# A change to a kernel

A Trainium2 kernel in raw Bass. Each change is traced through the code before it is run; then its result is given, and at the end why.

## The inputs

From the reference program:

~~~python
D_MODEL = 1024
BATCH = 1
SEQ = 512
DEPTH = 1
N_META = 16
ATT_HEADS = 4
ATT_HEAD_DIM = 64
ATT_V_DIM = 2 * ATT_HEAD_DIM
REC_HEADS = 4
REC_DK = 128
REC_DV = 128
ATT_WIDTH = ATT_HEADS * ATT_V_DIM
REC_WIDTH = REC_HEADS * REC_DV
MIX_WIDTH = ATT_WIDTH + REC_WIDTH
COL_SIZES = (
    ATT_HEADS * 2 * ATT_HEAD_DIM,
    ATT_HEADS * 2 * ATT_HEAD_DIM,
    ATT_WIDTH,
    REC_HEADS * REC_DK,
    REC_HEADS * REC_DK,
    REC_WIDTH,
    REC_WIDTH,
)
IN_COLS = sum(COL_SIZES)
SPLIT_POINTS = tuple(int(v) for v in np.cumsum(COL_SIZES)[:-1])
Q_BLOCK = 128
REC_CHUNK = 64
ROPE_THETA = 10000.0
PEER_HEADS = 8
PEER_QUERY_DIM = 256
N_KEYS = 128
N_EXPERTS = N_KEYS * N_KEYS
PEER_TOPK = 16
PEER_BLOCK = 128
EPS = 1e-6
EXPAND = 2
D_MIX = EXPAND * D_MODEL
D_SSD = D_MIX // 2
D_MLA = D_MIX - D_SSD
SSD_HEAD_DIM = 64
SSD_HEADS = D_SSD // SSD_HEAD_DIM
SSD_GROUPS = 2
SSD_HPG = SSD_HEADS // SSD_GROUPS
SSD_STATE = 128
CONV_WIDTH = 4
CHUNK = 128
MLA_HEADS = 8
D_FF = 2816
def setup_inputs(seed=0):
    out = dict(first_inputs(seed))
    for name, value in second_inputs(seed + 1).items():
        if name != "x":
            out[name + "_2"] = value
    return out
def setup_inputs(seed=0):
    import zlib
    import numpy as np
    out = dict(_drawn_inputs(seed))
    spreads = {}
    factors = {'rec_norm_w': 3.631,
     'diff_lambda_k2': 6.195,
     'diff_subln_w': 2.832,
     'final_norm_w': 2.75,
     'norm_ffn1_2': 2.745,
     'conv_b_2': 7.426,
     'd_skip_2': 28.158,
     'ssd_norm_w_2': 9.423,
     'q_norm_w_2': 8.0,
     'kv_norm_w_2': 3.312,
     'mla_norm_w_2': 9.015,
     'norm_ffn2_2': 3.38}
    for name, (base, spread) in spreads.items():
        noise = np.random.default_rng([zlib.crc32(name.encode()), seed]).standard_normal(out[name].shape)
        drawn = base * np.exp(spread * noise) if base else spread * noise
        out[name] = __import__('jax').numpy.asarray(drawn.astype(out[name].dtype))
    for name, factor in factors.items():
        out[name] = (out[name] * factor).astype(out[name].dtype)
    return out
~~~

## The kernel

This version passes the check below. Parts that the changes do not touch are left out, as marked.

~~~python
import math
from contextlib import ExitStack
import concourse.bass as bass
import numpy as np
from concourse import mybir
F32 = mybir.dt.float32
F32R = mybir.dt.float32r
U32 = mybir.dt.uint32
I32 = mybir.dt.int32
ALU = mybir.AluOpType
ACT = mybir.ActivationFunctionType
AX = mybir.AxisListType
P = 128
D = 1024
KC = D // P
T = 512
TT = T // P
NM = 16
NT = NM + T
HALF = NT // 2
BANK = 512
# ... lines 22 to 24 left out
AH, AHD, AV = 4, 64, 128
# ... lines 26 to 28 left out
PH, TOPK, NK = 8, 16, 128
# ... lines 30 to 34 left out
MH, NOPE, ROPE, MV = 8, 64, 32, 128
QKD = NOPE + ROPE
# ... lines 37 to 39 left out
        self.engine, self.semaphore, self.count, self.base = engine, semaphore, start, 0
    def link(self, instruction):
        self.count += 1
        instruction.then_inc(self.semaphore, 1)
        self.engine.wait_ge(self.semaphore, self.base + self.count)
class Core:
    def __init__(self, nc, ctx):
        self.nc, self.ctx, self.steps, self.sems = nc, ctx, {}, {}
    def sem(self, name):
        if name not in self.sems:
            self.sems[name] = [self.nc.alloc_semaphore(name=numbered(name)), 0]
        return self.sems[name][0]
# ... lines 52 to 55 left out
    def chain(self, engine, name):
        if name not in self.steps:
            self.steps[name] = Chain(engine, self.sem(name), 0)
        self.steps[name].engine = engine
        return self.steps[name]
class Signal:
    def __init__(self, core, name):
        self.core, self.name, self.handle = core, name, core.sem(name)
# ... lines 64 to 67 left out
        self.core.sems[self.name][1] = self.base + n
# ... lines 69 to 72 left out
def sbuf(nc, ctx, name, shape, dtype=F32):
    return ctx.enter_context(nc.sbuf_tensor(numbered(name), shape, dtype))
def psum(nc, ctx, name, shape):
    return ctx.enter_context(nc.psum_tensor(numbered(name), shape, F32))
# ... lines 77 to 84 left out
def norm_to_features(core, x, ident, feat, scale, bias=None, meta=None, rstd_out=None):
# ... lines 86 to 88 left out
    with ExitStack() as ctx:
# ... lines 90 to 92 left out
        diag = sbuf(nc, ctx, "norm_diag", [P, TT + 1, P])
# ... lines 94 to 105 left out
        def _(act):
            act.wait_ge(ss_clear.handle, ss_clear.at(1))
            for n, t in enumerate(range(SUMS_ACT)):
                if n:
                    act.wait_ge(sq_done.handle, sq_done.at(n))
                src, rows = tiles[t]
# ... lines 112 to 115 left out
            for f in range(KC):
                act.wait_ge(whole.handle, whole.at(f + 1))
                act.activation(feat.high[:, f, first:first + T], full[:, f % 4, :], ACT.Copy).then_inc(high.handle, 1)
        @block.vector
        def _(dve):
# ... lines 121 to 123 left out
            for n, t in enumerate(range(SUMS_ACT, n_tiles)):
                if n:
                    dve.wait_ge(sq_dve.handle, sq_dve.at(n))
                src, rows = tiles[t]
                dve.tensor_tensor_reduce(out=sq[0:rows, 1, :], in0=src, in1=src, scale=1.0, scalar=0.0, op0=ALU.mult,
                                         op1=ALU.add, accum_out=ss[0:rows, t:t + 1]).then_inc(sq_dve.handle, 1)
# ... lines 130 to 132 left out
            dve.reciprocal(rstd[:, 0:n_tiles], rstd[:, 0:n_tiles]).then_inc(ms_ready.handle, 1)
# ... lines 134 to 164 left out
        def _(pe):
            pe.wait_ge(diag_ready.handle, diag_ready.at(1))
            for f in range(KC):
                if f == 7:
                    pe.wait_ge(whole.handle, whole.at(1))
                for t in range(TT):
                    last = pe.matmul(banks[f % 7][:, t * P:(t + 1) * P], x[:, t, f * P:(f + 1) * P], diag[:, t, :],
                                     start=True, stop=True)
                last.then_inc(turned.handle, 1)
            if meta is not None:
                for f in range(KC):
                    last = pe.matmul(mbank[:, f * NM:(f + 1) * NM], meta[:, f * P:(f + 1) * P], diag[0:NM, TT, 0:NM],
# ... lines 177 to 181 left out
def load_first(core, t, dram):
    nc = core.nc
    with ExitStack() as ctx:
        loaded = core.sem("loaded")
# ... lines 186 to 190 left out
        dots, exps = core.sem("small_dots"), core.sem("small_exps")
        block = ctx.enter_context(nc.Block())
        n_loads = 12
        c_in = core.sem("c_in")
        @block.sync
        def _(sp):
            sp.dma_start(t.c_col[:, :], dram["c_2"]).then_inc(c_in, 16)
            sp.dma_start(t.meta[:, :], dram["meta_tokens"]).then_inc(loaded, 16)
            sp.dma_start(t.x[:, :, :], dram["x"].rearrange("o (t p) d -> p (o t) d", p=P)).then_inc(loaded, 16)
            sp.dma_start(t.ident[:, :], dram["ident"]).then_inc(loaded, 16)
# ... lines 201 to 203 left out
            for n, name in enumerate(("diff_lambda_q1", "diff_lambda_k1", "diff_lambda_q2", "diff_lambda_k2")):
                sp.dma_start(lam_in[:, n, :], dram[name].broadcast_to([P, AHD])).then_inc(loaded, 16)
            sp.dma_start(t.mixed_scale[:, 0:AH], dram["diff_subln_w"]).then_inc(loaded, 16)
            sp.dma_start(t.mixed_scale[:, AH:AH + RH], dram["rec_norm_w"]).then_inc(loaded, 16)
        @block.vector
        def _(dve):
            chain = core.chain(dve, "dve_step")
            dve.wait_ge(loaded, 16 * n_loads)
            for n in range(2):
                last = dve.tensor_tensor_reduce(out=lam_junk[:, n, :], in0=lam_in[:, 2 * n, :], in1=lam_in[:, 2 * n + 1, :],
                                                scale=1.0, scalar=0.0, op0=ALU.mult, op1=ALU.add,
                                                accum_out=lam_e[:, n:n + 1])
# ... lines 216 to 219 left out
            chain.link(dve.tensor_scalar(t.mixed_scale[:, 0:AH], t.mixed_scale[:, 0:AH], 1.0 - LAM0, None, ALU.mult))
            dve.wait_ge(exps, 2)
            chain.link(dve.tensor_tensor(t.neg_lam[:, :], lam_e[:, 1:2], lam_e[:, 0:1], ALU.subtract))
            chain.link(dve.tensor_scalar(t.neg_lam[:, :], t.neg_lam[:, :], -LAM0, None, ALU.add))
            chain.link(dve.tensor_tensor(lb_top[:, :], lb_in[:, 0, :], lb_in[:, 1, :], ALU.add))
            chain.link(dve.reciprocal(lb_top[:, :], lb_top[:, :]))
# ... lines 226 to 228 left out
        def _(act):
            act.wait_ge(c_in, 16)
            act.activation(t.c_col[:, :], t.c_col[:, :], ACT.Silu)
            act.wait_ge(dots, 1)
            act.activation(lam_e[:, :], lam_e[:, :], ACT.Exp).then_inc(exps, 1)
            act.activation(lb_in[:, :, :], lb_in[:, :, :], ACT.Exp).then_inc(exps, 1)
# ... lines 235 to 240 left out
def token_slabs(source, ranges, first, width=BANK):
    return [Slab(source[:, k:k + 2, :], True, ranges, list(range(first, first + len(ranges))), k, width)
            for k in range(0, KC, 2)]
def project(core, feat, slabs, moves, beside=None, beside_dve=None, before_moves=None, beside_act=None):
    nc = core.nc
    RAW, RING, BANKS = 3, 2, 8
    N = len(slabs)
    with ExitStack() as ctx:
        w_raw = sbuf(nc, ctx, "proj_raw", [P, RAW, D])
        w = Parts(core, ctx, "proj_w", [P, RING, D])
        banks = [psum(nc, ctx, f"proj_bank{i}", [P, BANK]) for i in range(BANKS)]
# ... lines 252 to 260 left out
        def _(sp):
            for n, slab in enumerate(slabs):
# ... lines 263 to 267 left out
        def _(pe):
            for n, slab in enumerate(slabs):
# ... lines 270 to 291 left out
        def _(act):
            def weights_high(n):
# ... lines 294 to 297 left out
                act.activation(w.high[:, n % RING, 0:taken(slab)], w_raw[:, n % RAW, 0:taken(slab)], ACT.Copy)\
# ... lines 299 to 302 left out
            for n, slab in enumerate(slabs):
                act.wait_ge(used.handle, used.at(n + 1))
                if n + 2 < N:
# ... lines 306 to 308 left out
                for e in (slab.outs if not slab.wide or slab.k0 == KC - 2 else []):
# ... lines 310 to 312 left out
                    for i, (dst, rows, cols) in enumerate(moves[e]):
                        last = act.activation(dst, banks[e % BANKS][rows, cols], ACT.Copy)
                    last.then_inc(moved.handle, 1)
                if beside_act is not None:
                    beside_act(act, n)
            out_done.total = closed
        @block.vector
        def _(dve):
            for n, slab in enumerate(slabs):
                dve.wait_ge(high.handle, high.at(n + 1))
                dve.tensor_tensor(w.low[:, n % RING, 0:taken(slab)], w_raw[:, n % RAW, 0:taken(slab)],
                                  w.high[:, n % RING, 0:taken(slab)].bitcast(F32), ALU.subtract).then_inc(low.handle, 1)
                if beside_dve is not None:
                    beside_dve(dve, n, moved)
        if beside is not None:
            beside(block)
        for i, ring in enumerate(w_in):
            ring.used(16 * len(range(i, N, RAW)))
# ... lines 331 to 338 stand in the diff
    for b in range(FBL):
        slabs.append(feature_slab(dram["w_in_f"], b, halves, len(moves)))
        moves += [[(t.fm[:, b, at:at + n], slice(0, P), slice(0, n))] for at, n in halves]
    for c in range(3):
        ranges = tiles + ([(0, P)] if c < 2 else [])
        slabs += token_slabs(dram["w_in_t"][c], ranges, len(moves))
        moves += [[(t.tm[:, c, tile, :], slice(0, P), slice(0, BANK))] for tile in range(TT)]
# ... lines 346 to 353 stand in the diff
        def beside(block):
            @block.gpsimd
            def _(pool):
                pool.memset(t.ada_acc[:, :], 0.0).then_inc(acc_clear, 1)
# ... lines 358 to 378 stand in the diff
    nc = core.nc
    with ExitStack() as ctx:
        turn = sbuf(nc, ctx, "turn", [P, P])
        cos = sbuf(nc, ctx, "cos", [P, NT])
        sin = sbuf(nc, ctx, "sin", [P, NT])
        swung = sbuf(nc, ctx, "swung", [P, 2, NT])
        bank = [psum(nc, ctx, f"rot_bank{i}", [P, 2, BANK]) for i in range(2)]
        tables, turned, swung_done = [core.sem(f"rope_{n}") for n in ("tables", "turned", "swung")]
        block = ctx.enter_context(nc.Block())
        @block.sync
        def _(sp):
            sp.dma_start(turn[:, :], dram["rope_turn"]).then_inc(tables, 16)
            sp.dma_start(cos[:, :], dram["rope_cos"]).then_inc(tables, 16)
            sp.dma_start(sin[:, :], dram["rope_sin"]).then_inc(tables, 16)
        @block.tensor
        def _(pe):
            pe.wait_ge(tables, 48)
            for b in range(2 * AH):
                if b >= 2:
                    pe.wait_ge(swung_done, b - 1)
                for half in range(2):
                    last = pe.matmul(bank[b % 2][:, half, 0:HALF], turn[:, :], t.fm[:, b, half * HALF:(half + 1) * HALF],
                                     start=True, stop=True)
                last.then_inc(turned, 1)
        @block.vector
        def _(dve):
            chain = core.chain(dve, "dve_step")
            for b in range(2 * AH):
                dve.wait_ge(turned, b + 1)
                dve.tensor_tensor(swung[:, b % 2, :].rearrange("p (a n) -> p a n", a=2), bank[b % 2][:, :, 0:HALF],
                                  sin[:, :].rearrange("p (a n) -> p a n", a=2), ALU.mult).then_inc(swung_done, 1)
                chain.link(dve.tensor_tensor(t.fm[:, b, :], t.fm[:, b, :], cos[:, :], ALU.mult))
                dve.wait_ge(swung_done, b + 1)
                chain.link(dve.tensor_tensor(t.fm[:, b, :], t.fm[:, b, :], swung[:, b % 2, :], ALU.add))
def first_attention(core, t, dram):
# ... lines 414 to 434 stand in the diff
        @block.tensor
# ... lines 436 to 455 stand in the diff
            def sums(u):
                h, i = units[u]
                pe.wait_ge(turned_moved, 2 * u + 2)
# ... lines 459 to 537 stand in the diff
    GATES = ((2, 0.5), (5, 1.0), (8, 0.5))
    Q, K = 2 * AH, 2 * AH + RH
    HALVES = [64, 32, 16, 8, 4, 2, 1]
    LV = len(HALVES)
    XR, BR = 3, 3
    W = RH * RK
    with ExitStack() as ctx:
        cum = sbuf(nc, ctx, "cum", [P, RH, NT])
        keep = sbuf(nc, ctx, "keep", [P, NT])
        row_i = sbuf(nc, ctx, "row_i", [P, P], I32)
        col_i = sbuf(nc, ctx, "col_i", [P, P], I32)
        apart_i = sbuf(nc, ctx, "apart_i", [P, P], I32)
        apart = sbuf(nc, ctx, "apart", [P, P])
        inside = sbuf(nc, ctx, "inside", [P, LV + 1, P])
        qe = sbuf(nc, ctx, "qe", [P, RH, NT])
        kd = sbuf(nc, ctx, "kd", [P, RH, NT])
        e_last = sbuf(nc, ctx, "e_last", [P, RH, TT - 1])
        xl = sbuf(nc, ctx, "xl", [P, XR, RH, T])
        pairs = t.fm[:, 0:TT, 0:W].rearrange("p n (h s) -> p n h s", s=P)
        keys = sbuf(nc, ctx, "keys_t", [P, 2, W])
        state = t.fm[:, TT:2 * TT, 0:W].rearrange("p m (h v) -> p m h v", v=RK)
        ones = sbuf(nc, ctx, "ones", [P, P])
        norm_w = sbuf(nc, ctx, "norm_w", [P, 3, KC])
        cols = psum(nc, ctx, "mod_cols", [P, 3, 2, KC])
        gate_bank = [psum(nc, ctx, f"mod_gate{i}", [P, BANK]) for i in range(2)]
        k_bank = psum(nc, ctx, "k_bank", [P, W])
        s_bank = psum(nc, ctx, "s_bank", [P, W])
        l_bank = [psum(nc, ctx, f"l_bank{i}", [P, RH, P]) for i in range(BR)]
        norms_in, ones_ready, cols_done, gates_done, gates_moved = [
            core.sem(f"mod_{n}") for n in ("norms_in", "ones", "cols", "gates", "gates_moved")]
        counted, apart_ready, told_apart, masks, sigmoids, gated, logs, cum_done, decays, exps, keys_ready = [
            core.sem(f"gla_{n}") for n in ("counted", "apart_ready", "told_apart", "masks", "sigmoids", "gated", "logs",
                                           "cum", "decays", "exps", "keys_ready")]
        diffs, halves_exp, xl_ready, l_done, l_moved = [
            core.sem(f"gla_{n}") for n in ("diffs", "halves_exp", "xl_ready", "l_done", "l_moved")]
        k_turned, k_moved, s_summed, s_ready, o_summed, o_moved = [
            core.sem(f"scan_{n}") for n in ("k_turned", "k_moved", "s_summed", "s_ready", "o_summed", "o_moved")]
        block = ctx.enter_context(nc.Block())
        q, k = t.fm[:, Q:Q + RH, :], t.fm[:, K:K + RH, :]
        def span(m):
            return slice(0, NM) if m == 0 else slice(NM + (m - 1) * P, NM + m * P)
        def size(m):
            return NM if m == 0 else P
        def values(m):
            return t.tm_meta[:, 1, :] if m == 0 else t.tm[:, 1, m - 1, :]
        def side(ap, b, upper):
            return ap.rearrange("p h (m w u) -> p h m w u", w=2, u=b)[:, :, :, int(upper), :]
        def real(ap):
            return ap[:, :, NM:NT]
# ... lines 587 to 597 left out
        def _(act):
# ... lines 599 to 603 left out
            act.activation(qe[:, :, :], cum[:, :, :], ACT.Exp).then_inc(exps, 1)
            act.activation(e_last[:, :, :], cum[:, :, NM + P - 1:NM + 3 * P:P], ACT.Exp).then_inc(exps, 1)
            act.wait_ge(decays, 1)
            act.activation(kd[:, :, :], kd[:, :, :], ACT.Exp).then_inc(exps, 1)
            def halves(lv):
                act.wait_ge(diffs, lv + 1)
                act.activation(xl[:, lv % XR, :, :], xl[:, lv % XR, :, :], ACT.Exp).then_inc(halves_exp, 1)
            def move_gate(u):
                act.wait_ge(gates_done, u + 1)
                act.activation(t.gate[:, u // 2, (u % 2) * BANK:(u % 2 + 1) * BANK], gate_bank[u % 2][:, :], ACT.Copy,
                               scale=GATES[u // 2][1]).then_inc(gates_moved, 1)
            def move_keys(m):
# ... lines 616 to 618 left out
                act.activation(keys[0:size(m), m % 2, :], k_bank[0:size(m), :], ACT.Copy).then_inc(k_moved, 1)
# ... lines 620 to 629 left out
            for n in range(TT):
                act.wait_ge(o_summed, n + 1)
                act.activation(t.rec[:, n, :], gate_bank[n % 2][:, :], ACT.Copy).then_inc(o_moved, 1)
        @block.vector
        def _(dve):
# ... lines 635 to 637 left out
            chain.link(dve.memset(keep[:, NM:NT:P], 0.0))
# ... lines 639 to 641 left out
            for h in range(RH):
                last = dve.tensor_scalar(t.fm[:, K + h, :], t.fm[:, K + h, :], t.one_lb[:, h:h + 1], t.lb[:, h:h + 1],
# ... lines 644 to 656 left out
            dve.tensor_tensor(kd[:, :, 0:NM], cum[:, :, NM - 1:NM].broadcast_to([P, RH, NM]), cum[:, :, 0:NM], ALU.subtract)
# ... lines 658 to 717 left out
        def _(pe):
# ... lines 719 to 761 left out
            def outputs(n):
                pe.wait_ge(l_moved, LV * TT + n + 1)
                pe.wait_ge(s_ready, n + 1)
                if n >= 2:
                    pe.wait_ge(o_moved, n - 1)
                else:
                    pe.wait_ge(gates_moved, 6)
                for h in range(RH):
                    w = slice(h * RK, (h + 1) * RK)
                    out = gate_bank[n % 2][:, w]
                    pe.matmul(out, pairs[:, n, h, :], values(n + 1)[:, w], start=True, stop=False)
                    last = pe.matmul(out, qe[:, h, span(n + 1)], state[:, n, h, :], start=False, stop=True)
                last.then_inc(o_summed, 1)
# ... lines 775 to 790 left out
def first_merge(core, t, dram):
    nc = core.nc
    with ExitStack() as ctx:
# ... lines 794 to 798 left out
        w_loaded = [core.sem(f"w_out_in{i}") for i in range(2)]
        squared, ms_ready, rstd_ready, gates, scaled, turned, moved, out_done, out_used = [
            core.sem(f"merge_{n}") for n in ("squared", "ms", "rstd", "gates", "scaled", "turned", "moved", "out_done", "out_used")]
        sums = core.sem("merge_sums")
        block = ctx.enter_context(nc.Block())
        def half(tile, part):
# ... lines 805 to 810 left out
        def _(act):
            for tile in range(TT):
                if tile >= 2:
                    act.wait_ge(sums, tile - 1)
# ... lines 815 to 817 left out
            act.activation(t.tm[:, 2, :, :], t.tm[:, 2, :, :], ACT.Silu).then_inc(gates, 1)
            act.wait_ge(ms_ready, 1)
            act.activation(ss[:, :, :], ss[:, :, :], ACT.Sqrt).then_inc(rstd_ready, 1)
            for f in range(KC):
                act.wait_ge(turned, f + 1)
                act.activation(feat[:, f, :], banks[f][:, :], ACT.Copy, scale=t.mixed_scale[:, f:f + 1]).then_inc(moved, 1)
        @block.vector
        def _(dve):
            chain = core.chain(dve, "dve_step")
            for tile in range(TT):
                dve.wait_ge(squared, 2 * tile + 2)
                dve.tensor_reduce(ss[:, tile, :], sq[:, tile % 2, :].rearrange("p (h v) -> p h v", v=P), AX.X, ALU.add)\
                   .then_inc(sums, 1)
            dve.wait_ge(sums, TT)
            chain.link(dve.tensor_scalar(ss[:, :, :], ss[:, :, :], 1.0 / P, EPS, ALU.mult, ALU.add))
            dve.reciprocal(ss[:, :, :], ss[:, :, :]).then_inc(ms_ready, 1)
# ... lines 834 to 852 left out
        def _(pe):
            pe.wait_ge(scaled, 2 * TT)
            for f in range(KC):
                for tile in range(TT):
                    src = half(tile, f // 4)[:, (f % 4) * P:(f % 4 + 1) * P]
# ... lines 858 to 868 left out
def norm_rows(core, t, w_dram, src, dst):
    nc = core.nc
    with ExitStack() as ctx:
# ... lines 872 to 890 left out
        def _(dve):
# ... lines 892 to 894 left out
            dve.reciprocal(ss[:, :], ss[:, :]).then_inc(ms_ready.handle, 1)
# ... lines 896 to 902 left out
def peer_queries(core, t, dram, feat, query, keys, hidden, rstd, scores_pad):
    slabs = [feature_slab(dram["peer_w_query"], b, [(0, T)], b) for b in range(2 * PH)]
    with ExitStack() as ctx:
        w = sbuf(core.nc, ctx, "ffn_norm_row", [P, D])
        loads = core.sem("peer_loads")
# ... lines 908 to 922 left out
def peer_scores(core, t, dram, query, keys, scores):
    nc = core.nc
    QB = 2 * PH
    with ExitStack() as ctx:
        sbank = [psum(nc, ctx, f"sbank{i}", [P, TT, NK]) for i in range(4)]
        s_done, s_moved, s_moved_act = [core.sem(f"peer_{n}") for n in ("s_done", "s_moved", "s_moved_act")]
# ... lines 929 to 939 left out
        def _(dve):
            for b in range(0, QB, 2):
                dve.wait_ge(s_done, b + 1)
                dve.tensor_copy(scores[:, :, b, :], sbank[b % 4][:, :, :]).then_inc(s_moved, 1)
        @block.scalar
        def _(act):
            for b in range(1, QB, 2):
                act.wait_ge(s_done, b + 1)
                act.activation(scores[:, :, b, :], sbank[b % 4][:, :, :], ACT.Copy).then_inc(s_moved_act, 1)
def peer_experts(core, t, dram, hidden, scores):
    nc = core.nc
    RING, UNITS, AHEAD = 8, TT * PH, 2
    SETS = AHEAD + 1
    with ExitStack() as ctx:
        rows = sbuf(nc, ctx, "rows", [P, RING, 2 * D])
        hid = sbuf(nc, ctx, "hid", [P, 3, RING])
        diag = sbuf(nc, ctx, "diag", [P, RING, P])
# ... lines 957 to 973 left out
        step_in = core.sem("step16_in")
        got = [core.sem(f"rows_in{i}") for i in range(RING)]
        routed, logits, exped, gated = [core.sem(f"peer_{n}") for n in ("routed", "logits", "exped", "gated")]
        dotted, diag_ready, slot_free, added = [core.sem(f"peer_{n}") for n in ("dotted", "diag_ready", "slot_free", "added")]
# ... lines 978 to 993 left out
        def _(dve):
# ... lines 995 to 1072 left out
            for unit in range(UNITS):
                tile = unit // PH
                steps = route(unit + AHEAD) if unit + AHEAD < UNITS else iter(())
                for k in range(TOPK):
# ... lines 1077 to 1079 left out
                    dve.tensor_tensor_reduce(out=rows[:, b, 0:D], in0=rows[:, b, 0:D], in1=hidden[:, tile, :],
                                             scale=1.0, scalar=0.0, op0=ALU.mult, op1=ALU.add,
                                             accum_out=hid[:, 0, b:b + 1]).then_inc(dotted, 1)
# ... lines 1083 to 1089 left out
        def _(act):
            chain = core.chain(act, "act_step")
            def exponentials(unit):
# ... lines 1093 to 1095 left out
                act.activation(soft[:, 1, :], soft[:, 0, :], ACT.Exp).then_inc(exped, 1)
            for unit in range(AHEAD):
                exponentials(unit)
            for unit in range(UNITS):
                act.wait_ge(gated, unit + 1)
                for k in range(TOPK):
# ... lines 1102 to 1105 left out
                    chain.link(act.activation(hid[:, 2, b:b + 1], hid[:, 1, b:b + 1], ACT.Copy,
                                              scale=gates[:, unit % SETS, k:k + 1]))
# ... lines 1108 to 1124 left out
def add_product(core, t, act_t, n_blocks, w_rows, gate):
    nc = core.nc
    RAW, RING = 3, 2
    with ExitStack() as ctx:
# ... lines 1129 to 1143 left out
        def _(act):
            for f in range(n_blocks):
# ... lines 1146 to 1149 left out
                act.activation(w.high[:, f % RING, :], w_raw[:, f % RAW, :], ACT.Copy).then_inc(high.handle, 1)
# ... lines 1151 to 1184 left out
def swiglu(core, t, scale, shift, gate, w_gate, w_up, w_down):
    nc = core.nc
    W = KC * P
    with ExitStack() as outer:
        act_t = Parts(core, outer, "act_t", [P, FB, T])
        with ExitStack() as ctx:
# ... lines 1191 to 1223 left out
            def _(act):
                def weights_high(f):
# ... lines 1226 to 1229 left out
                    act.activation(w.high[:, f % 2, :, :], w_raw[:, f % 2, :, :], ACT.Copy).then_inc(high.handle, 1)
                weights_high(0)
                weights_high(1)
                for f in range(FB):
# ... lines 1234 to 1238 left out
                    act.activation(act_t.high[:, f, :], silu[:, f % 2, :], ACT.Copy).then_inc(act_high.handle, 1)
# ... lines 1240 to 1264 left out
def second_projection(core, t, dram, feat, m):
# ... lines 1266 to 1268 left out
    rows, cols = slice(0, P), slice(0, BANK)
# ... lines 1270 to 1277 left out
    with ExitStack() as ctx:
# ... lines 1279 to 1289 left out
        loads, conv_done, dt_stage, exp_stage, ang_ready = [
            core.sem(f"ssd_{n}") for n in ("loads", "conv", "dt_stage", "exp_stage", "ang_ready")]
# ... lines 1292 to 1297 left out
        for name, dst, at, width in (("w_z0", m.z, 0, BANK), ("w_z1", m.z, BANK, BANK), ("w_cq", m.latent, 0, QL),
                                     ("w_ckv", m.latent, QL, KVL)):
# ... lines 1300 to 1360 left out
        def beside_act(act, n):
# ... lines 1362 to 1365 left out
            if n == DT_EXP:
                act.wait_ge(dt_stage, 1)
                act.activation(soft[:, 0, :], soft[:, 0, :], ACT.Exp).then_inc(exp_stage, 1)
                act.activation(heads[:, 2:3], heads[:, 1:2], ACT.Exp).then_inc(exp_stage, 1)
# ... lines 1370 to 1377 left out
def ssd_prepare(core, t, dram, m):
    nc = core.nc
    XB = 8
    with ExitStack() as ctx:
# ... lines 1382 to 1386 left out
        bank = [psum(nc, ctx, f"prep_bank{i}", [P, BANK]) for i in range(4)]
        row_bank = [psum(nc, ctx, f"row_bank{i}", [P, TT, P]) for i in range(2)]
        small = psum(nc, ctx, "prep_small", [P, TT, 2, SH])
        consts, turned, moved_act, small_done, cb_done, cb_moved, rows_done, rows_used = [
            core.sem(f"prep_{n}") for n in ("consts", "turned", "moved_act", "small", "cb", "cb_moved", "rows",
                                            "rows_used")]
        diffs, exps, small_moved, ends, ends_exp = [
            core.sem(f"prep_{n}") for n in ("diffs", "exps", "small_moved", "ends", "ends_exp")]
# ... lines 1395 to 1467 left out
        def move(act, b):
            act.wait_ge(turned, b + 1)
            src = bank[b % 2][:, :].rearrange("p (c s) -> p c s", c=TT)
            dst = m.x_tok[:, :, b * P:(b + 1) * P] if b < XB else m.b_tok[:, :, b - XB, :]
            act.activation(dst, src, ACT.Copy).then_inc(moved_act, 1)
        @block.scalar
        def _(act):
            act.wait_ge(small_moved, 1)
            act.activation(m.e_cum[:, :, :], a_tok[:, :, 1, :], ACT.Exp)
            for r in range(SH):
                act.wait_ge(rows_used, r + 1)
                act.activation(m.between[:, r, :, :], m.between[:, r, :, :], ACT.Exp).then_inc(exps, 1)
# ... lines 1480 to 1483 left out
            act.activation(to_end[:, :, :], to_end[:, :, :], ACT.Exp).then_inc(ends_exp, 1)
def ssd_chunks(core, t, dram, m):
    nc = core.nc
    G = HPG * SHD
    with ExitStack() as ctx:
# ... lines 1489 to 1493 left out
        diag_done, carry_done, state_done, state_ready, y_used, carry_used = [
            core.sem(f"chunk_{n}") for n in ("diag", "carry", "state", "state_ready", "y_used", "carry_used")]
# ... lines 1496 to 1557 left out
def mla_projection(core, t, dram, m, a):
# ... lines 1559 to 1561 left out
    with ExitStack() as ctx:
# ... lines 1563 to 1571 left out
        bank = [psum(nc, ctx, f"mla_bank{i}", [P, BANK]) for i in range(8)]
        loads, squared, ms_ready, rstd, scaled, turned, moved, projected, proj_moved = [
            core.sem(f"mla_{n}") for n in ("loads", "squared", "ms", "rstd", "scaled", "turned", "moved", "projected",
                                           "proj_moved")]
        rot_done, swung_done, rotated, k_copied = [core.sem(f"mla_{n}") for n in ("rot_done", "swung", "rotated", "k_copied")]
        block = ctx.enter_context(nc.Block())
        NB = QK3 + KV2
        units = [("q", h, 0) for h in range(MH)] + [("k", h, 0) for h in range(MH)] + \
# ... lines 1580 to 1588 left out
        def _(act):
            n = 0
            for part, (lo, hi) in enumerate(((0, QL), (QL, QL + KVL))):
                for tile in range(TT):
# ... lines 1593 to 1595 left out
                    act.activation(sq[:, 0:hi - lo], m.latent[:, tile, lo:hi], ACT.Square,
                                   accum_out=ss[:, part, tile:tile + 1]).then_inc(squared, 1)
# ... lines 1598 to 1600 left out
            for f in range(NB):
                act.wait_ge(turned, f + 1)
                act.activation(lat_t[:, f, :], bank[f][:, :], ACT.Copy, scale=lat_norm[:, f:f + 1]).then_inc(moved, 1)
            for u, (kind, i, c) in enumerate(units):
                act.wait_ge(projected, u + 1)
                if kind == "q":
                    act.activation(a.q[:, i, :], bank[u % 5][0:QKD, :], ACT.Copy).then_inc(proj_moved, 1)
                elif kind == "k":
                    act.activation(a.k[0:NOPE, i, :], bank[u % 5][0:NOPE, :], ACT.Copy).then_inc(proj_moved, 1)
                else:
                    act.activation(a.v[:, i, c * BANK:(c + 1) * BANK], bank[u % 5][:, :], ACT.Copy).then_inc(proj_moved, 1)
        @block.vector
        def _(dve):
# ... lines 1614 to 1618 left out
            dve.reciprocal(ss[:, :, :], ss[:, :, :]).then_inc(ms_ready, 1)
# ... lines 1620 to 1624 left out
            for n in range(MH + 1):
                ap = m.k_rope[R, :] if n == 0 else a.q[R, n - 1, :]
                dve.wait_ge(rot_done, n + 1)
                dve.tensor_tensor(swung[R, n % 2, :], bank[5 + n % 2][R, :], m.sin[R, :], ALU.mult).then_inc(swung_done, 1)
# ... lines 1629 to 1640 left out
        def _(pe):
# ... lines 1642 to 1648 left out
            def rotate(n):
# ... lines 1650 to 1654 left out
                pe.matmul(bank[5 + n % 2][R, :], turn[R, :], ap, start=True, stop=True).then_inc(rot_done, 1)
# ... lines 1656 to 1676 left out
def mla_attention(core, t, dram, m, a):
    nc = core.nc
    scale = 1.0 / math.sqrt(QKD)
    units = [(h, i) for h in range(MH) for i in range(TT)]
    N = len(units)
    SR = 3
    with ExitStack() as ctx:
        mask = sbuf(nc, ctx, "mask2", [P, P])
        prob = sbuf(nc, ctx, "prob2", [P, 2, T])
        p_turned = sbuf(nc, ctx, "p_turned", [P, 2, TT, P])
        sq = sbuf(nc, ctx, "group_sq", [P, D // SG])
        stat = sbuf(nc, ctx, "stat2", [P, SR, 4])
        score = [psum(nc, ctx, f"score2_{i}", [P, T]) for i in range(SR)]
        turn_bank = [psum(nc, ctx, f"turn2_bank{i}", [P, TT, P]) for i in range(2)]
        out_bank = [psum(nc, ctx, f"out2_bank{i}", [P, MV]) for i in range(2)]
        group_squared, mask_in, scored, max_ready, exp_done, turned, turned_moved, summed, out_moved = [
            core.sem(f"mat_{n}") for n in ("group_squared", "mask_in", "scored", "max", "exp", "turned", "turned_moved", "summed", "out_moved")]
# ... lines 1694 to 1698 left out
        def _(pe):
            def scores(u):
                h, i = units[u]
                if u >= SR:
                    pe.wait_ge(exp_done, u - SR + 1)
                pe.matmul(score[u % SR][:, 0:(i + 1) * P], a.q[:, h, i * P:(i + 1) * P], a.k[:, h, 0:(i + 1) * P],
                          start=True, stop=True).then_inc(scored, 1)
# ... lines 1706 to 1739 left out
        def _(act):
            for u, (h, i) in enumerate(units):
# ... lines 1742 to 1745 left out
                act.activation(prob[:, u % 2, 0:n], score[u % SR][:, 0:n], ACT.Exp, bias=stat[:, u % SR, 1:2], scale=scale,
                               accum_out=stat[:, u % SR, 2:3]).then_inc(exp_done, 1)
                if u >= 1:
                    out(act, u - 1)
                if u < SG * TT:
# ... lines 1751 to 1753 left out
                    act.activation(sq[:, :], m.y[:, tile, group * D // SG:(group + 1) * D // SG], ACT.Square,
                                   accum_out=m.ss[:, tile, group:group + 1]).then_inc(group_squared, 1)
            out(act, N - 1)
        @block.vector
        def _(dve):
# ... lines 1759 to 1768 left out
            for u, (h, i) in enumerate(units):
                n = (i + 1) * P
                dve.wait_ge(scored, u + 1)
                diag = score[u % SR][:, i * P:(i + 1) * P]
# ... lines 1773 to 1779 left out
def mix_features(core, t, dram, m, a, feat):
    nc = core.nc
    with ExitStack() as ctx:
# ... lines 1783 to 1837 left out
        def _(pe):
            pe.wait_ge(scaled_ssd, SG * TT)
            for f in range(2 * KC):
# ... lines 1841 to 1844 left out
                src = m.y if f < KC else a.out
# ... lines 1846 to 1900 left out
def build(nc, dram, out):
    NAMES.clear()
    with ExitStack() as ctx:
        core = Core(nc, ctx)
        t = Tensors()
        t.x = sbuf(nc, ctx, "x", [P, TT, D])
        t.ident = sbuf(nc, ctx, "ident", [P, P])
        t.scale = sbuf(nc, ctx, "mod_scale", [P, 3, KC])
# ... lines 1909 to 1937 left out
        with ExitStack() as peer:
            scores = sbuf(nc, peer, "scores", [P, TT * 2 * PH + 2, NK])
# ... lines 1940 to 2043 left out
    dram = {}
    for name, a in arrays.items():
        dram[name] = nc.dram_tensor(f"in_{name}", a.shape, mybir.dt.from_np(a.dtype), kind="ExternalInput").ap()
# ... lines 2047 to 2050 left out
~~~

## The check

Each version is built for the chip and then run in the instruction-level simulator with its race detector on. The run must end, and the outputs must be finite and agree with the reference within bounds. A version can fail by a data race, a semaphore race, a deadlock, NaN or inf, wrong values, a read of memory that it has not written, or a refusal by the build. The simulator fills memory that was never written with NaN and refuses most reads of bytes that still belong to an earlier tile.

## Change 1, to the kernel above

~~~diff
--- before.py
+++ after.py
@@ -331,8 +331,8 @@
         for s, n in ((high, N), (low, N), (used, N), (out_done, out_done.total), (moved, len(moves))):
             s.used(n)
 def first_projection(core, t, dram, feat):
-    FBL, ACH = 16, 1536
-    PARTS, PER_SLAB = 9 * D // ACH, 2
+    FBL, ACH, DEEP = 16, 768, 4
+    PARTS, PER_SLAB = 9 * D // ACH, 4
     halves = [(0, HALF), (HALF, HALF)]
     tiles = [(NM + tile * P, P) for tile in range(TT)]
     slabs, moves = [], []
@@ -346,8 +346,8 @@
         if c < 2:
             moves.append([(t.tm_meta[:, c, :], slice(0, NM), slice(0, BANK))])
     with ExitStack() as ctx:
-        ada = sbuf(core.nc, ctx, "ada", [P, 2, ACH])
-        ada_in = [core.sem(f"ada_in{i}") for i in range(2)]
+        ada = sbuf(core.nc, ctx, "ada", [P, DEEP, ACH])
+        ada_in = [core.sem(f"ada_in{i}") for i in range(DEEP)]
         ada_used, acc_clear, acc_bias = core.sem("ada_used"), core.sem("acc_clear"), core.sem("acc_bias")
         N = PARTS * KC
         assert N <= PER_SLAB * len(slabs)
@@ -358,21 +358,21 @@
                 pool.wait_ge(acc_clear, 1)
                 pool.dma_start(t.ada_acc[0:1, :], dram["b_ada_2"]).then_inc(acc_bias, 16)
                 for n in range(N):
-                    if n >= 2:
-                        pool.wait_ge(ada_used, n - 1)
+                    if n >= DEEP:
+                        pool.wait_ge(ada_used, n - DEEP + 1)
                     k, part = n // PARTS, n % PARTS
-                    pool.dma_start(ada[:, n % 2, :], dram["w_ada_2"][0, k * P:(k + 1) * P, part * ACH:(part + 1) * ACH])\
-                        .then_inc(ada_in[n % 2], 16)
+                    pool.dma_start(ada[:, n % DEEP, :], dram["w_ada_2"][0, k * P:(k + 1) * P, part * ACH:(part + 1) * ACH])\
+                        .then_inc(ada_in[n % DEEP], 16)
         def beside_dve(dve, slab, moved):
             for n in range(PER_SLAB * slab, min(N, PER_SLAB * (slab + 1))):
                 if n == 0:
                     dve.wait_ge(acc_bias, 16)
                 k, part = n // PARTS, n % PARTS
-                dve.wait_ge(ada_in[n % 2], 16 * (n // 2 + 1))
+                dve.wait_ge(ada_in[n % DEEP], 16 * (n // DEEP + 1))
                 if n >= PARTS:
                     dve.wait_ge(ada_used, n - PARTS + 1)
                 acc = t.ada_acc[:, part * ACH:(part + 1) * ACH]
-                dve.scalar_tensor_tensor(acc, ada[:, n % 2, :], t.c_col[:, k:k + 1], acc, ALU.mult, ALU.add)\
+                dve.scalar_tensor_tensor(acc, ada[:, n % DEEP, :], t.c_col[:, k:k + 1], acc, ALU.mult, ALU.add)\
                    .then_inc(ada_used, 1)
         project(core, feat, slabs, moves, beside, beside_dve)
 def rotate_first(core, t, dram):
@@ -414,21 +414,29 @@
     nc = core.nc
     scale = AHD ** -0.5
     units = [(h, i) for h in range(AH) for i in range(TT)]
+    N = len(units)
+    FIT = NM + (TT - 1) * P
     with ExitStack() as ctx:
         mask = sbuf(nc, ctx, "mask", [P, P])
         prob = sbuf(nc, ctx, "prob", [P, 2, 2, NT])
         weight = sbuf(nc, ctx, "weight", [P, 2, NT])
         w_turned = sbuf(nc, ctx, "w_turned", [P, 2, TT, P])
         w_meta = sbuf(nc, ctx, "w_meta", [NM, 2, P])
-        stat = sbuf(nc, ctx, "stat", [P, 2, 2, 4])
-        score = [psum(nc, ctx, f"score{i}", [P, 2 * BANK]) for i in range(2)]
+        stat = sbuf(nc, ctx, "stat", [P, 2, 2, 6])
+        score = [psum(nc, ctx, f"score{i}", [P, 3, BANK]) for i in range(2)]
         turn_bank = psum(nc, ctx, "turn_bank", [P, TT, P])
-        meta_bank = psum(nc, ctx, "meta_bank", [NM, P])
-        out_bank = [psum(nc, ctx, f"out_bank{i}", [P, P]) for i in range(2)]
+        last_bank = psum(nc, ctx, "out_bank", [P, 3, P])
         mask_in = core.sem("mask_in")
         scored, max_ready, exp_done, weighed, turned, turned_moved, summed, out_moved = [
             core.sem(f"att_{n}") for n in ("scored", "max", "exp", "weighed", "turned", "turned_moved", "summed", "out_moved")]
         block = ctx.enter_context(nc.Block())
+        def pieces(u, half):
+            i = units[u][1]
+            n = NM + (i + 1) * P
+            bank = score[u % 2]
+            if n <= BANK:
+                return [(bank[:, half, 0:n], 0, n)]
+            return [(bank[:, half, 0:FIT], 0, FIT), (bank[:, 2, half * P:(half + 1) * P], FIT, P)]
         @block.sync
         def _(sp):
             sp.dma_start(mask[:, :], dram["causal"]).then_inc(mask_in, 16)
@@ -436,20 +444,20 @@
         def _(pe):
             def scores(u):
                 h, i = units[u]
+                if u >= 2:
+                    pe.wait_ge(exp_done, 2 * (u - 1))
                 for half in range(2):
-                    if u >= 1:
-                        pe.wait_ge(exp_done, 2 * (u - 1) + half + 1)
                     rows = slice(half * AHD, (half + 1) * AHD)
                     q = t.fm[rows, h, NM + i * P:NM + (i + 1) * P]
-                    pe.matmul(score[half][:, BANK - NM:BANK], q, t.fm[rows, AH + h, 0:NM], start=True, stop=True)
-                    pe.matmul(score[half][:, BANK:BANK + (i + 1) * P], q, t.fm[rows, AH + h, NM:NM + (i + 1) * P],
-                              start=True, stop=True).then_inc(scored, 1)
+                    for out, at, n in pieces(u, half):
+                        last = pe.matmul(out, q, t.fm[rows, AH + h, at:at + n], start=True, stop=True)
+                    last.then_inc(scored, 1)
             def turn(u):
                 h, i = units[u]
                 pe.wait_ge(weighed, u + 1)
                 if u >= 1:
                     pe.wait_ge(turned_moved, 2 * u)
-                pe.transpose(meta_bank[:, :], weight[:, u % 2, 0:NM], t.ident[:, :])
+                pe.transpose(last_bank[0:NM, 2, :], weight[:, u % 2, 0:NM], t.ident[:, :])
                 for j in range(i + 1):
                     last = pe.transpose(turn_bank[:, j, :], weight[:, u % 2, NM + j * P:NM + (j + 1) * P], t.ident[:, :])
                 last.then_inc(turned, 1)
@@ -459,79 +467,84 @@
                 if u >= 2:
                     pe.wait_ge(out_moved, u - 1)
                 v = slice(h * AV, (h + 1) * AV)
-                pe.matmul(out_bank[u % 2][:, :], w_meta[:, u % 2, :], t.tm_meta[:, 0, v], start=True, stop=False)
+                pe.matmul(last_bank[:, u % 2, :], w_meta[:, u % 2, :], t.tm_meta[:, 0, v], start=True, stop=False)
                 for j in range(i + 1):
-                    last = pe.matmul(out_bank[u % 2][:, :], w_turned[:, u % 2, j, :], t.tm[:, 0, j, v],
+                    last = pe.matmul(last_bank[:, u % 2, :], w_turned[:, u % 2, j, :], t.tm[:, 0, j, v],
                                      start=False, stop=(j == i))
                 last.then_inc(summed, 1)
             scores(0)
-            for u in range(len(units)):
-                if u + 1 < len(units):
-                    scores(u + 1)
+            scores(1)
+            for u in range(N):
                 if u >= 1:
                     sums(u - 1)
                 turn(u)
-            sums(len(units) - 1)
+                if u + 2 < N:
+                    scores(u + 2)
+            sums(N - 1)
         def move_turned(act, u):
             i = units[u][1]
             act.wait_ge(turned, u + 1)
             if u >= 2:
                 act.wait_ge(summed, u - 1)
-            act.activation(w_meta[:, u % 2, :], meta_bank[:, :], ACT.Copy).then_inc(turned_moved, 1)
+            act.activation(w_meta[:, u % 2, :], last_bank[0:NM, 2, :], ACT.Copy).then_inc(turned_moved, 1)
             act.activation(w_turned[:, u % 2, 0:i + 1, :], turn_bank[:, 0:i + 1, :], ACT.Copy).then_inc(turned_moved, 1)
         @block.scalar
         def _(act):
-            for u, (h, i) in enumerate(units):
-                n = NM + (i + 1) * P
+            for u in range(N):
                 for half in range(2):
                     act.wait_ge(max_ready, 2 * u + half + 1)
                     if u >= 2:
                         act.wait_ge(weighed, u - 1)
-                    act.activation(prob[:, u % 2, half, 0:n], score[half][:, BANK - NM:BANK - NM + n], ACT.Exp,
-                                   bias=stat[:, u % 2, half, 1:2], scale=scale,
-                                   accum_out=stat[:, u % 2, half, 2:3]).then_inc(exp_done, 1)
+                    for c, (src, at, n) in enumerate(pieces(u, half)):
+                        last = act.activation(prob[:, u % 2, half, at:at + n], src, ACT.Exp, bias=stat[:, u % 2, half, 1:2],
+                                              scale=scale, accum_out=stat[:, u % 2, half, 2 + c:3 + c])
+                    last.then_inc(exp_done, 1)
                 if u >= 1:
                     move_turned(act, u - 1)
-            move_turned(act, len(units) - 1)
+            move_turned(act, N - 1)
         @block.vector
         def _(dve):
             chain = core.chain(dve, "dve_step")
             dve.wait_ge(mask_in, 16)
             def maxima(u):
-                h, i = units[u]
-                n = NM + (i + 1) * P
                 for half in range(2):
+                    own = stat[:, u % 2, half, :]
                     dve.wait_ge(scored, 2 * u + half + 1)
-                    diag = score[half][:, BANK + i * P:BANK + (i + 1) * P]
+                    parts = pieces(u, half)
+                    diag = parts[-1][0][:, parts[-1][2] - P:parts[-1][2]]
                     chain.link(dve.tensor_tensor(diag, diag, mask[:, :], ALU.add))
-                    chain.link(dve.reduce_max(stat[:, u % 2, half, 0:1], score[half][:, BANK - NM:BANK - NM + n], AX.X))
-                    dve.tensor_scalar(stat[:, u % 2, half, 1:2], stat[:, u % 2, half, 0:1], -scale, None, ALU.mult)\
-                       .then_inc(max_ready, 1)
+                    for c, (src, at, n) in enumerate(parts):
+                        last = dve.reduce_max(own[:, 4 * c:4 * c + 1], src, AX.X)
+                    chain.link(last)
+                    if len(parts) == 2:
+                        chain.link(dve.tensor_tensor(own[:, 0:1], own[:, 0:1], own[:, 4:5], ALU.max))
+                    dve.tensor_scalar(own[:, 1:2], own[:, 0:1], -scale, None, ALU.mult).then_inc(max_ready, 1)
             def weights(u):
                 h, i = units[u]
                 n = NM + (i + 1) * P
                 dve.wait_ge(exp_done, 2 * u + 2)
-                for half in range(2):
-                    chain.link(dve.reciprocal(stat[:, u % 2, half, 3:4], stat[:, u % 2, half, 2:3]))
-                chain.link(dve.tensor_tensor(stat[:, u % 2, 1, 3:4], stat[:, u % 2, 1, 3:4], t.neg_lam[:, :], ALU.mult))
+                own = stat[:, u % 2, :, :]
+                if len(pieces(u, 0)) == 2:
+                    chain.link(dve.tensor_tensor(own[:, :, 2:3], own[:, :, 2:3], own[:, :, 3:4], ALU.add))
+                chain.link(dve.reciprocal(own[:, :, 5:6], own[:, :, 2:3]))
+                chain.link(dve.tensor_tensor(own[:, 1, 5:6], own[:, 1, 5:6], t.neg_lam[:, :], ALU.mult))
                 if u >= 2:
                     dve.wait_ge(turned, u - 1)
-                chain.link(dve.tensor_scalar(weight[:, u % 2, 0:n], prob[:, u % 2, 0, 0:n], stat[:, u % 2, 0, 3:4],
-                                             None, ALU.mult))
-                dve.scalar_tensor_tensor(weight[:, u % 2, 0:n], prob[:, u % 2, 1, 0:n], stat[:, u % 2, 1, 3:4],
+                chain.link(dve.tensor_scalar(weight[:, u % 2, 0:n], prob[:, u % 2, 0, 0:n], own[:, 0, 5:6], None, ALU.mult))
+                dve.scalar_tensor_tensor(weight[:, u % 2, 0:n], prob[:, u % 2, 1, 0:n], own[:, 1, 5:6],
                                          weight[:, u % 2, 0:n], ALU.mult, ALU.add).then_inc(weighed, 1)
             def outputs(u):
                 h, i = units[u]
                 dve.wait_ge(summed, u + 1)
-                dve.tensor_copy(t.mixed[:, i, h * AV:(h + 1) * AV], out_bank[u % 2][:, :]).then_inc(out_moved, 1)
+                dve.tensor_copy(t.mixed[:, i, h * AV:(h + 1) * AV], last_bank[:, u % 2, :]).then_inc(out_moved, 1)
             maxima(0)
-            for u in range(len(units)):
-                if u + 1 < len(units):
+            for u in range(N):
+                if u + 1 < N:
                     maxima(u + 1)
                 weights(u)
                 if u >= 1:
                     outputs(u - 1)
-            outputs(len(units) - 1)
+            outputs(N - 1)
 def gated_scan(core, t, dram):
     nc = core.nc
     PARTS = ((0, 1), (3, 4), (6, 7))
~~~

### Trace

1. Hunks in order.
 - `first_projection` constants: ACH 1536 to 768, DEEP = 4, PER_SLAB 2 to 4.
 - `ada` becomes [P, 4, 768], with four `ada_in` semaphores.
 - The Pool load loop and `beside_dve` take ring index n % DEEP.
 - `first_attention` allocations: `stat` gets 6 columns; `score` becomes two tensors of 3 banks; `meta_bank` and both `out_bank` tensors become `last_bank` [P, 3, P]; `pieces` is new.
 - PE: `scores` goes by unit parity and runs two units ahead; `turn` and `sums` write `last_bank`.
 - ACT: exponentials per piece, accumulators in columns 2 and 3; `move_turned` reads `last_bank[0:NM, 2, :]`.
 - DVE: maxima per piece, denominators added, reciprocal in column 5, `outputs` reads `last_bank[:, u % 2, :]`.

2. Ada counts. PARTS = 9216/768 = 12 and N = 12·8 = 96. There are 16 + 3·4 = 28 slabs, so PER_SLAB·28 = 112 and the assert holds. `ada` stays 4·768 = 3072 floats per partition, as 2·1536 was, so SBUF is unchanged.

3. Ada ring. Load n = 4 waits `ada_used` >= 1, so product 0 has read slot 0. Load 50 waits 47, so product 46, the last user of slot 2, is done. Load 95 waits 92, so product 91 is done. DVE at n = 4 waits `ada_in[0]` >= 32, at n = 95 `ada_in[3]` >= 16·24 = 384. Only one DMA per slot is in flight, so each semaphore value is exact. Product 12 reads the accumulator of product 0 and waits `ada_used` >= 1. Product 0 waits `acc_bias`, which follows the memset. This hunk closes.

4. `pieces`. n is 144, 272, 400, 528 for i = 0..3. The first three fit in bank `half`. For i = 3, n = 528 > 512, giving 400 columns in bank `half` and 128 in bank 2 at `half * P`. FIT = 16 + 384 = 400, and 400 + 128 = 528. Every matmul stays in one bank and under 512 columns. The diagonal is the last 128 columns of the last piece in each case. PSUM space: 3 + 3 + 1 + 1 = 8 banks of 2 KiB.

5. Score buffer reuse. `scores(2)` waits `exp_done` >= 2, both halves of unit 0; `scores(15)` waits 28, units 0 to 13. The exponentials wait `max_ready`, so DVE is finished with that buffer too. Byte reuse is ordered.

6. Is there a cycle? PE issues scores 0, 1, turn 0, scores 2, sums 0, turn 1, scores 3. DVE issues maxima 0, maxima 1, weights 0, maxima 2, weights 1, outputs 0. ACT issues exp 0, exp 1, move 0, exp 2, move 1. `turn(0)` needs weights 0, which needs exp 0. `scores(2)` needs exp 0. maxima 2 needs `scores(2)`, which needs nothing of weights 1. `sums(0)` needs move 0, which follows `turn(0)`. At the end, `sums(15)` needs move 15, which needs `turn(15)`. No cycle.

7. Statistics. Column 0 or 4 takes the maxima (4·c), 1 the bias, 2 + c the sums, 5 the reciprocal: 6 columns suffice. Only when there are two parts are columns 4 and 3 read, and both were then written. The link is on the second `reduce_max`; VectorE is a strict FIFO, so its completion is taken to cover the first. ACT rewrites columns 2 and 3 after `weighed` >= u - 1, the end of weights(u - 2). Each DVE instruction has at most one PSUM tensor input. Operands are legal.

8. Written bits. `sums` opens with start=True in `last_bank`, clearing bits of the whole bank but not data. PE finishes all accumulating matmuls of one unit before `turn` writes there, so no open group is cut. In bank 2 of `score`, half 1's start clears half 0's bits; half 0 is one complete matmul, so its value stays. Values are right so far as arithmetic goes.

9. `last_bank` holds 3·128·4 = 1536 bytes, and one bank is 2048, so all three parts lie in one bank. Can two engines be in it together? Take u = 1. DVE issues `weights(1)`, whose last instruction raises `weighed` to 2, then `outputs(0)`, which waits `summed` >= 1 and reads `last_bank[:, 0, :]`. PE issues `sums(0)`, raising `summed` to 1, then `turn(1)`, which waits `weighed` >= 2 and `turned_moved` >= 2, then writes `last_bank[0:NM, 2, :]`.

10. Does anything order `turn(1)` against `outputs(0)`? The wait on `weighed` covers only the instruction before `outputs(0)`. `turned_moved` comes from ACT's move 0, which does not wait for DVE's output copy. `out_moved` is first awaited in `sums(2)`. The two are unordered, and the same `weighed` increment releases the transpose as DVE reaches the copy. Bytes are disjoint (slot 2 against slot 0), but the bank is shared and partitions 0 to 15 lie in a quadrant that DVE reads. The Trainium skill's PSUM page says that a TensorE write and a VectorE access to one bank × quadrant raise PSUM_COLLISION even at disjoint columns, and that the hardware does not arbitrate.

11. Further cases. ACT's `move_turned(1)` waits `turned` >= 2 and reads slot 2, also unordered with DVE's `outputs(0)`; two readers collide too by the same page. `sums(1)` writes slot 1 after `turned_moved` >= 4, with no wait on `outputs(0)`, since `out_moved` is awaited only from u = 2.

12. Bank 2 of `score`, first at u = 3 (h = 0, i = 3). PE's half 0 writes `bank[:, 2, 0:128]` and raises `scored` to 7. Half 1 then writes `bank[:, 2, 128:256]` with no wait between. DVE on `scored` >= 7 adds the mask in place at `bank[:, 2, 0:128]`. Nothing holds DVE until half 1 is written, so PE may write the bank while DVE reads and writes it. Likewise, ACT's exponential of half 0 and DVE's maxima of half 1 can meet in bank 2.

13. Ranking. Ring counts, space, waits on reused bytes, written bits and progress all close. What remains is bank sharing between engines with no order, met first at u = 1 in `last_bank` and again at u = 3 in bank 2 of `score`. No byte is shared in these pairs, so a detector that compares bytes alone would let the version through, which leaves real doubt. By the bank rule the forecast is a PSUM bank conflict, counted as a data race.

Verdict before the run: it fails with a data race (chance of passing: 39 in 100).

### Result

The version failed with a data race.

~~~text
PsumBankConflict: PSUM bank conflict (core 0): PE WRITE(out_bank) and the earlier DVE READ(out_bank) both use PSUM bank 7, partitions 0-31, and nothing orders them: the earlier instruction is DVE instruction #221 and engine PE is only synchronized with DVE instructions through #220.
Prior Instruction I-2771 : DVE TensorCopy wait:S[att_summed]>=1 out=[dt.float32@mixed_set:[[2048, 128], [1, 128]]] in=[dt.float32@out_bank_set:[[384, 128], [1, 128]]]  update:S[att_out_moved]++1
Current Instruction I-2339 :  PE Matmult wait:S[att_turned_moved]>=2 out=[dt.float32@out_bank_set+256:[[384, 16], [1, 128]]] in=[dt.float32@ident_set:[[128, 128], [1, 128]], dt.float32@weight_set+528:[[1056, 128], [1, 16]]] start_tensor_calc=True stop_tensor_calc=True is_transpose=True tile_size=(128, 32) tile_position=(0, 0) 
~~~

## Trying a fix

Step 10 found it: DVE #221 is `outputs(0)`, the PE write is the transpose of `turn(1)`, and bank 7 is `last_bank`. A repair must make `turn` await `out_moved`. Step 12's shared bank 2 needs one bank per half; only odd units have i = 3, leaving `score[0]`'s third bank unused.

~~~diff
--- before.py
+++ after.py
@@ -437,5 +437,5 @@
             if n <= BANK:
                 return [(bank[:, half, 0:n], 0, n)]
-            return [(bank[:, half, 0:FIT], 0, FIT), (bank[:, 2, half * P:(half + 1) * P], FIT, P)]
+            return [(bank[:, half, 0:FIT], 0, FIT), (score[half][:, 2, 0:P], FIT, P)]
         @block.sync
         def _(sp):
@@ -458,4 +458,5 @@
                 if u >= 1:
                     pe.wait_ge(turned_moved, 2 * u)
+                    pe.wait_ge(out_moved, u)
                 pe.transpose(last_bank[0:NM, 2, :], weight[:, u % 2, 0:NM], t.ident[:, :])
                 for j in range(i + 1):
~~~

`turn(u)` now follows `outputs(u - 1)`, so its transpose, ACT's move and `sums(u)` are ordered after that copy. The copy needs `sums(u - 1)`, issued earlier on PE, and `maxima(u + 1)`, whose scores were issued one iteration before: no cycle. The tail banks are reused four units later, behind `exp_done`. Space stays at 8 banks. The remaining doubt is a fault after this phase that the stop hid. Chance of passing: 88 in 100.

The patched version passed the check.

The run confirms that the check no longer stops, at `last_bank` or later; the patched version was not run on a chip. The wait on `out_moved` cures the reported pair. No run tested the `score[half]` hunk alone, but by the code it separates the halves. Overlap is given up: `turn(u)`, and `scores(u + 2)` behind it on PE, now follow `outputs(u - 1)`. The older `out_moved` wait in `sums` is now redundant. The words "must" and "needs" before the run were too strong: issuing `outputs(u - 1)` before `weights(u)` on DVE would also put the copy under the wait on `weighed`, and waits could order the two halves in one bank. No run tested the first.

## Why change 1 failed

The deciding rule is bank × quadrant, not bytes: the message applies it, and the Trainium skill's PSUM page states it. Before the change, `meta_bank` and the two `out_bank` tensors were separate, so the turned meta weights and the output copies never shared a bank.

A chip could be harmed: the same page reports an error status and wrong data for colliding readers, even at disjoint columns, if the two accesses overlap in time.

The trace in hindsight. Steps 9 and 10 decided it: the shared bank, the pair, and the wait that stops one DVE instruction short. The result settles the doubt in step 13: the detector compares banks, not bytes alone.

The sharing of step 12 was not reached by the failing run. Step 12 omitted that the halves contract over different 64-row tiles, so two PE writes also shared that bank with only queue order between them; by the PSUM page's rule on row tiles that is a hazard too. In the patched version each half's tail has its own bank, which removes both. The pairs of step 11 go with the wait in `turn`, since ACT's move and `sums` follow that transpose.

To carry over. When a change puts several PSUM regions into one bank, list every pair of engines that touches any slot, and find the wait that orders each pair by bank and quadrant, even where the columns are disjoint. List PE writes from different row tiles as well.
